# A change to a kernel

A Trainium2 kernel in raw Bass. Each change is traced through the code before it is run; then its result is given, and at the end why.

## The inputs

From the reference program:

~~~python
D_MODEL = 1024
BATCH = 1
SEQ = 512
DEPTH = 2
GRID_W = 64
CTX_LEN = 256
HEAD_DIM = 64
ROPE_BASE = 10000.0
EPS = 1e-6
NEG_INF = -1e30
ATTN_SCALE = HEAD_DIM ** -0.5
Q_BLOCK = 128
CHUNK = 128
A_GROUPS = 4
A_GROUP_DIM = 128
A_WIDTH = A_GROUPS * A_GROUP_DIM
B_HEADS = 4
B_QK_WIDTH = 2 * B_HEADS * HEAD_DIM
B_V_DIM = 2 * HEAD_DIM
B_V_WIDTH = B_HEADS * B_V_DIM
KV_START = 2 * A_WIDTH + B_QK_WIDTH
EVEN_IN = 2 * A_WIDTH + 2 * B_QK_WIDTH + B_V_WIDTH
EVEN_OUT = A_WIDTH + B_V_WIDTH
C_HEADS = 16
C_KV_HEADS = 4
C_GROUP = C_HEADS // C_KV_HEADS
WINDOW = 128
C_Q_WIDTH = C_HEADS * HEAD_DIM
C_KV_WIDTH = C_KV_HEADS * HEAD_DIM
C_IN = C_Q_WIDTH + 2 * C_KV_WIDTH
FFN_HIDDEN = ((8 * D_MODEL + 3 * 256 - 1) // (3 * 256)) * 256
N_EVEN = (DEPTH + 1) // 2
N_ODD = DEPTH // 2
ALPHA = (2 * DEPTH) ** 0.25
BETA = (8 * DEPTH) ** -0.25
LN_EPS = 1e-6
D_FF = ((math.ceil(8 * D_MODEL / 3) + 255) // 256) * 256
RWKV_HEAD = 64
D_A = 3 * D_MODEL // 4
H_A = D_A // RWKV_HEAD
def setup_inputs(seed=0):
    out = dict(first_inputs(seed))
    for name, value in second_inputs(seed + 1).items():
        if name != "x":
            out[name + "_2"] = value
    return out
def setup_inputs(seed=0):
    import zlib
    import numpy as np
    out = dict(_drawn_inputs(seed))
    spreads = {}
    factors = {'norm1_g': 8.0,
     'norm2_g': 6.718,
     'sgu_b': 3.604,
     'diff_lq1': 200.0,
     'diff_lk1': 4.423,
     'diff_lq2': 4.447,
     'diff_subln_g': 8.0,
     'odd_sink': 8.0,
     'final_g': 2.812,
     'ctx_2': 14.806,
     'ada_b_2': 5.44,
     'ev_w2_2': 8.0,
     'ev_a0_2': 8.0,
     'ev_a2_2': 6.339,
     'ev_k_k_2': 170.932,
     'ev_k_a_2': 6.936,
     'ev_r_k_2': 3.054,
     'ev_lnx_g_2': 200.0,
     'ev_lnx_b_2': 200.0,
     'ev_pool_scale_2': 37.187,
     'od_rpb_2': 64.0}
    for name, (base, spread) in spreads.items():
        noise = np.random.default_rng([zlib.crc32(name.encode()), seed]).standard_normal(out[name].shape)
        drawn = base * np.exp(spread * noise) if base else spread * noise
        out[name] = __import__('jax').numpy.asarray(drawn.astype(out[name].dtype))
    for name, factor in factors.items():
        out[name] = (out[name] * factor).astype(out[name].dtype)
    return out
~~~

## The kernel

This version passes the check below. Parts that the changes do not touch are left out, as marked.

~~~python
import math
from contextlib import ExitStack
import concourse.bass as bass
from concourse import mybir
F32 = mybir.dt.float32
F32R = mybir.dt.float32r
ALU = mybir.AluOpType
ACT = mybir.ActivationFunctionType
AX = mybir.AxisListType
P = 128
D = 1024
KC = D // P
LAT, CTX = 512, 256
TOK = LAT + CTX
# ... lines 15 to 75 left out
class Feed:
# ... lines 77 to 83 left out
        for _, n, pattern in plan:
# ... lines 85 to 87 left out
    def count(self, stage, j):
        _, _, pattern = self.plan[stage]
        slot = pattern[j][0]
        before = self.base[stage][slot] + sum(1 for e in pattern[:j] if e[0] == slot)
        return slot, before, sum(1 for e in pattern if e[0] == slot)
    def issue(self, sp, stage, i, ahead=None, only=None):
        for j, (slot, src, mul, off) in enumerate(self.plan[stage][2]):
            if only is not None and j != only:
                continue
            slot, before, per = self.count(stage, j)
# ... lines 98 to 119 left out
    def wait(self, pe, i, j):
        slot, before, per = self.count(self.at, j)
        pe.wait_ge(self.landed[slot], 16 * per * i + 16 * (before + 1))
        return slot
    def done(self, matmul, j):
        matmul.then_inc(self.used[self.count(self.at, j)[0]], 1)
    def wait_done(self, eng, i, j):
        slot, before, per = self.count(self.at, j)
        eng.wait_ge(self.used[slot], per * i + before + 1)
class Split:
    def __init__(self, k, st, slots, width=KC * P):
# ... lines 131 to 138 left out
    def write_high(self, act, i, j, base=0):
        feed = self.k.feed
        slot, before, per = feed.count(feed.at, j)
# ... lines 142 to 145 left out
    def write_low(self, pool, i, j, base=0):
        feed = self.k.feed
        slot, before, per = feed.count(feed.at, j)
# ... lines 149 to 152 left out
    def wait(self, pe, i, j):
        feed = self.k.feed
        slot, before, per = feed.count(feed.at, j)
# ... lines 156 to 159 left out
    def products_of(self, pe, dst, weights, values, first=True, last=True):
# ... lines 161 to 164 left out
class ModulationProducts:
# ... lines 166 to 193 left out
    def turn(self, pe, bank, at, rows, n):
        return pe.matmul(bank[:, bass.ds(at, 2)], rows[:, n * P:(n + 1) * P], self.pick[:, :], start=True, stop=True)
class SideModulation:
    def __init__(self, k, st, names, groups=6 * D // 512, bank=6, at=0):
# ... lines 198 to 201 left out
        self.bank, self.acc = k.ps[:, bank, at:at + 8 * groups], k.ps[:, 7, :]
# ... lines 203 to 234 left out
    def turn(self, pe, group):
# ... lines 236 to 238 left out
        for n in range(4):
            mm = self.products.turn(pe, self.bank, 8 * group + 2 * n, self.rows, n)
        mm.then_inc(self.turned, 1)
    def finish(self, dve, dst, bias):
        dve.wait_ge(self.turned, self.groups)
        both = self.bank.rearrange("p (n s) -> p n s", s=2)
# ... lines 245 to 250 left out
def program(nc, io, out):
# ... lines 252 to 255 left out
    with ExitStack() as ctx:
# ... lines 257 to 262 left out
        k.ones = sb("ones", [P, P])
        k.eps = sb("eps", [P, 2])
        k.ps = ctx.enter_context(nc.psum_tensor("ps", [P, 8, 512], F32))
# ... lines 266 to 283 left out
        with mixer(k, True, TOK, (4, TOK, 4, 512)):
# ... lines 285 to 290 left out
        with channel_mixer(k):
            feed_forward(k, TOK, 5, True, lambda st: rms_stream(k, st, TOK, "ffn", 0), ("c", "cc"), col(k, "ada_b", 48, 48))
        with mixer(k, True, 0, (8, LAT, 2, 256)):
            project_in(k, "window_in", WINDOW_WORK, 6, LAT, rope=True,
                       stream=lambda st: rms_stream(k, st, TOK, "mixer", 1, bank=4))
# ... lines 296 to 299 left out
        with channel_mixer(k):
            feed_forward(k, LAT, 5, True, lambda st: rms_stream(k, st, LAT, "ffn", 1), ("c2", "cc2"), col(k, "ada_b2", 0, 48))
        with mixer(k, True, TOK, lora=True):
# ... lines 303 to 308 left out
        project_out(k, TOK, 2, False, restore=True)
        with channel_mixer(k):
            feed_forward(k, TOK, 5, False, lambda st: layer_stream(k, st, TOK, "ffn", 0), ("c2", "cc2"), col(k, "ada_b2", 48, 48))
        with mixer(k, True, 0, (8, LAT + 64, 8, 1024)):
            project_in(k, "neighbour_in", NEIGHBOUR_WORK, 5, LAT, more=lambda sp: load_column_mask(k, sp),
                       stream=lambda st: layer_stream(k, st, TOK, "mixer", 1, by_columns=True, bank=4, r=3, root_stays=True,
                                                      squares=k.v[:, 0:3, :].rearrange("p t w -> p (t w)").rearrange("p (c t) -> p c t", c=4)))
# ... lines 316 to 323 left out
class mixer:
# ... lines 325 to 344 left out
class channel_mixer(mixer):
# ... lines 346 to 350 left out
def stream_buffers(k, stack, split):
    new = lambda name, dt: stack.enter_context(k.nc.sbuf_tensor(f"{name}{k.stage_no}", [P, KC, TOK], dt))
    k.split = split
    k.hn = (new("hn_high", F32R), new("hn_low", F32R)) if split else new("hn", F32)
def entry_tiles(work):
    return [tile for kind, tiles, *_ in work for tile in tiles]
# ... lines 357 to 386 left out
        out(io["od_out"]), *ffn(io["ffn_g3"], io["ffn_u3"], io["ffn_d3"]),
    ]
def side_plan(io):
    late = ("late", 8, [(s, io["ada0"], 4, 16 + s) for s in range(SIDE)])
    return [late] + [part for w in ("ada1", "ada2", "ada3") for h in range(2) for part in (
        ("first", 1, [(s % SIDE, io[w], 0, 24 * h + s) for s in range(4)]),
        ("up", HALF // 2, [(s % SIDE, io[w], 4, 24 * h + 4 + s) for s in range(4)]))]
def col(k, name, at=0, n=1):
    a = COL[name][0] + at
    return k.small[:, a:a + n]
def region(k, r, n=TOK):
    return k.psf[:, 1024 * r:1024 * r + n]
def load_inputs(k):
    with Stage(k, "load") as st:
        @st.block.sync
        def _(sp):
            for dst, src in ((k.small[:, :], k.io["small"]), (k.h[:, :, :], k.io["h0"])):
                sp.dma_start(dst, src).then_inc(k.setup_sem, 16)
            k.feed.issue(sp, 0, 0, ahead=True)
            sp.wait_ge(k.setup_sem, 32)
        @st.block.vector
        def _(dve):
            dve.memset(k.ones[:, :], 1.0)
            dve.memset(k.eps[:, 0:1], EPS)
            dve.memset(k.eps[:, 1:2], GN_EPS)
def store(k, out):
    with Stage(k, "store") as st:
        @st.block.sync
        def _(sp):
            sp.dma_start(out, k.h[:, :, 0:LAT]).then_inc(k.out_sem, 16)
            sp.wait_ge(k.out_sem, 16)
def modulation(k, c, cc, bias):
    feed = k.feed
    GROUPS = 4
    with ExitStack() as k.tmp, Stage(k, "modulation") as st:
        products = ModulationProducts(k, st, (c, cc))
# ... lines 423 to 429 stand in the diff
        def _(sp):
            products.load(sp)
            feed.program(sp)
        @st.block.gpsimd
        def _(pool):
            st.clear_last(pool)
        @st.block.scalar
        def _(act):
            products.scalar(act)
            act.sem_inc(loaded, KC)
            for c in range(KC):
                sums.scalar(act, c)
            norm.scalar(act)
        @st.block.tensor
        def _(pe):
            def turn(g):
                pe.wait_ge(rows_copied, g + 1)
                for n in range(4):
                    mm = products.turn(pe, outs, 8 * g + 2 * n, rows[:, g % 2, :], n)
                mm.then_inc(turned, 1)
            pe.wait_ge(products.vec_ready, 1)
            for g in range(GROUPS):
                if g >= 2:
                    pe.wait_ge(rows_copied, g - 1)
                for j in range(RING):
                    slot = feed.wait(pe, g, j)
                    for c_ in range(KC):
                        mm = products.product(pe, acc[:, g % 2, j * P:(j + 1) * P], c_, k.ring[:, slot, c_ * P:(c_ + 1) * P])
                    feed.done(mm, j)
                if g == 1:
                    pe.wait_ge(products.pick_ready, 1)
                if g > 0:
                    turn(g - 1)
                if g < 2:
                    for c_ in range(4 * g, 4 * g + 4):
                        sums.tensor(pe, c_)
# ... lines 466 to 480 left out
            both = outs.rearrange("p (n s) -> p n s", s=2)
            for s in range(2):
                dve.tensor_tensor(k.mod[:, 0:4 * GROUPS, s], both[:, :, s], col(k, bias, 0, 4 * GROUPS), ALU.add)
    feed.at += 1
def pad_bias(k, sp, zeros):
    sp.dma_start(k.padded.rearrange("(p r) c -> p r c", p=120),
                 zeros[0:120, 0:PADW].unsqueeze(1).to_broadcast([120, 2, PADW])).then_inc(k.bias_sem, 16)
    sp.wait_ge(k.bias_sem, 16)
    left = GRID_W - 16
    sp.dma_start(k.padded[:, left:left + DCOL], k.io["rpb"]).then_inc(k.bias_sem, 16)
    sp.wait_ge(k.bias_sem, 32)
def place_bias(k, sp, c):
    left = GRID_W - 16
    padded = k.padded.rearrange("(h r) c -> h r c", h=16)
    for half in range(2):
        for r in range(8):
            dst = k.bias_table[:, half, r, c, :, :]
            sp.dma_start(dst, padded[:, 7 - r:15 - r, left + 7 - 8 * half - c:left + 39 - 8 * half - c]).then_inc(k.bias_sem, 16)
def quarter_sums(k, pe, bank, values, q, first, last):
    for i in range(4):
        mm = pe.matmul(k.ps[32 * i:32 * i + 32, bank, 0:q], k.ones[:, 0:32], values[:, q * i:q * (i + 1)], start=first, stop=last)
    return mm
class StreamSums:
    def __init__(self, k, st, tokens, bank, updated, base, squares=None):
        self.k, self.tokens, self.bank, self.updated, self.base, self.sq = k, tokens, bank, updated, base, squares
        self.squared, self.summed = st.sem("stream_squared"), st.sem("stream_summed")
    def scalar(self, act, c):
        act.wait_ge(self.updated, self.base + c + 1)
        if c >= len(self.sq):
            act.wait_ge(self.summed, c - len(self.sq) + 1)
        act.activation(self.sq[c % len(self.sq)], self.k.h[:, c, 0:self.tokens], ACT.Square).then_inc(self.squared, 1)
    def tensor(self, pe, c):
        if self.sq:
            pe.wait_ge(self.squared, c + 1)
            values = self.sq[c % len(self.sq)]
        else:
# ... lines 517 to 522 stand in the diff
        self.pick, self.picks_ready = st.sb("pick", [P, 4, P], F32R), st.sem("picks_ready")
        self.factor = st.sb("factor", [P, self.q])
        self.high, self.low = st.sb("factor_high", [P, self.q], F32R), st.sb("factor_low", [P, self.q], F32R)
    def build(self, act):
        act.activation(self.pick[:, :, :], self.k.ones[:, :].unsqueeze(1).to_broadcast([P, 4, P]), ACT.Copy, scale=0.0)
        act.drain()
        for i in range(4):
            rows = slice(32 * i, 32 * i + 32)
            ins = act.activation(self.pick[rows, i, :], self.k.ones[rows, :], ACT.Copy, scale=1.0 / 32)
        ins.then_inc(self.picks_ready, 1)
    def add(self, pe, bank, values, first, last):
        return quarter_sums(self.k, pe, bank, values, self.q, first, last)
    def total(self, bank):
        return self.k.ps[:, bank, 0:self.q]
    def split(self, dve):
        dve.drain()
        dve.tensor_scalar(self.high[:, :], self.factor[:, :], 1.0, None, ALU.mult)
        dve.drain()
        return dve.tensor_tensor(self.low[:, :], self.factor[:, :], self.high[:, :].bitcast(F32), ALU.subtract)
    def spread(self, pe, dst):
        pe.wait_ge(self.picks_ready, 1)
        for i in range(4):
            edges = [self.q * i] + [e for e in (512,) if self.q * i < e < self.q * (i + 1)] + [self.q * (i + 1)]
            for a, b in zip(edges, edges[1:]):
                cols = slice(a - self.q * i, b - self.q * i)
                pe.matmul(dst[:, a:b], self.pick[:, i, :], self.high[:, cols], start=True, stop=False)
                mm = pe.matmul(dst[:, a:b], self.pick[:, i, :], self.low[:, cols], start=False, stop=True)
        return mm
def by_groups(x):
# ... lines 552 to 559 stand in the diff
        self.sums = None if rooted else TokenSums(k, st, self.normed)
        self.sq = st.sb("norm_sq", [P, 4, TOK]) if squares is None else squares
        self.gains, self.shifts = st.sb("norm_gains", [P, KC, 2]), st.sb("norm_shifts", [P, KC, 2])
        self.bank, self.root = bank, region(k, r, self.normed)
        self.squared, self.summed = st.sem("norm_squared"), st.sem("norm_summed")
        self.var_ready, self.root_ready = st.sem("norm_var_ready"), st.sem("norm_root_ready")
        self.split_ready, self.spread, self.scaled = st.sem("norm_root_split"), st.sem("norm_root_spread"), st.sem("norm_stream_scaled")
        self.high_ready, self.low_ready, self.low_pool = st.sem("norm_stream_high"), st.sem("norm_stream_low"), st.sem("norm_low_pool")
        self.by_pool = () if by_columns else (2, 4, 6)
        if offset is not None:
            self.mean_split, self.mean_spread = st.sem("norm_mean_split"), st.sem("norm_mean_spread")
            self.centred = st.sem("norm_centred")
        if kept:
            self.kept_root = self.root if root_stays else st.sb("kept_root", [P, self.normed])[:, :]
            self.keeps = st.sb("kept", [P, 2, KC])
            self.root_stays, self.keep_done = root_stays, st.sem("norm_stream_kept")
        if context:
            self.landed = st.sem("norm_context_landed")
    def load(self, sp):
        if self.context:
            sp.dma_start(self.k.h[:, :, LAT:TOK], self.k.io["ctx2"]).then_inc(self.landed, 16)
    def wait(self, pe, c):
        if c in self.by_pool:
            pe.wait_ge(self.low_pool, self.by_pool.index(c) + 1)
        else:
            pe.wait_ge(self.low_ready, c + 1 - sum(1 for e in self.by_pool if e < c))
    def after_split(self, pool):
        pool.wait_ge(self.split_ready, 1)
    def gpsimd(self, pool, only=None):
        k, n = self.k, self.tokens
        for c in self.by_pool if only is None else (only,):
            pool.wait_ge(self.high_ready, c + 1)
            pool.tensor_tensor(k.hn[1][:, c, 0:n], self.sq[:, c % 4, 0:n], k.hn[0][:, c, 0:n].bitcast(F32),
                               ALU.subtract).then_inc(self.low_pool, 1)
    def tensor(self, pe):
        n = self.normed
        if self.offset is not None:
            pe.wait_ge(self.mean_split, 1)
            self.sums.spread(pe, self.root).then_inc(self.mean_spread, 1)
# ... lines 599 to 604 stand in the diff
        n = self.normed
        for c in range(KC):
            act.wait_ge(self.centred, c + 1)
            if c >= 4:
                act.wait_ge(self.summed, c - 3)
            act.activation(self.sq[:, c % 4, 0:n], self.k.h[:, c, 0:n], ACT.Square).then_inc(self.squared, 1)
    def scalar(self, act):
        if self.offset is not None:
            self.sums.build(act)
            self.squares(act)
        self.roots(act)
        if self.offset is None:
            self.sums.build(act)
    def roots(self, act):
        act.wait_ge(self.var_ready, 1)
        act.activation(self.sums.factor[:, :], self.sums.factor[:, :], ACT.Sqrt).then_inc(self.root_ready, 1)
    def high(self, act, chunks=range(KC)):
        k = self.k
        for c in chunks:
            act.wait_ge(self.scaled, c + 1)
            if self.by_columns and c >= 2:
                act.wait_ge(self.low_ready, c - 1)
            for a, b, s in spans(self.tokens):
                src = self.sq[:, self.slot(c), a:b]
                dst = self.sq[:, 2 + c % 2, a:b] if self.by_columns else src if c in self.by_pool else k.hn[0][:, c, a:b]
                pieces = [(dst, src)]
                if self.by_columns and a == 0:
                    grid, groups = dst.rearrange("p (j r c) -> p j r c", r=8, c=8), by_groups(src)
                    pieces = [(grid[:, 0, :, :], groups[:, 7, :, :]), (grid[:, 1:8, :, :], groups[:, 0:7, :, :])]
                for to, part in pieces:
                    ins = act.activation(to, part, ACT.Identity, bias=self.shifts[:, c, s:s + 1])
            if self.by_columns or c in self.by_pool:
                act.drain()
                slot = 2 + c % 2 if self.by_columns else c % 4
                ins = act.activation(k.hn[0][:, c, 0:self.tokens], self.sq[:, slot, 0:self.tokens], ACT.Copy)
            ins.then_inc(self.high_ready, 1)
    def slot(self, c):
        return c % 2 if self.by_columns else c % 4
    def low(self, dve, c):
        k = self.k
        dve.wait_ge(self.high_ready, c + 1)
        if self.by_columns:
            n = self.tokens
            dve.tensor_tensor(k.hn[1][:, c, 0:n], self.sq[:, 2 + c % 2, 0:n], k.hn[0][:, c, 0:n].bitcast(F32),
                              ALU.subtract).then_inc(self.low_ready, 1)
            return
        for a, b, s in spans(self.tokens):
            ins = dve.scalar_tensor_tensor(out=k.hn[1][:, c, a:b], in0=self.sq[:, c % 4, a:b], scalar=self.shifts[:, c, s:s + 1],
                                           in1=k.hn[0][:, c, a:b].bitcast(F32), op0=ALU.add, op1=ALU.subtract)
        ins.then_inc(self.low_ready, 1)
    def scale(self, dve, c):
# ... lines 656 to 659 left out
        for a, b, s in spans(self.tokens):
# ... lines 661 to 663 left out
            else:
                ins = dve.scalar_tensor_tensor(out=dst, in0=src, scalar=gain, in1=self.root[:, a:b], op0=ALU.mult, op1=ALU.mult)
        ins.then_inc(self.scaled, 1)
    def centre(self, dve):
        n, sums = self.normed, self.sums
        dve.tensor_scalar(sums.factor[:, :], sums.total(self.bank), -1.0 / D, None, ALU.mult)
        sums.split(dve).then_inc(self.mean_split, 1)
        dve.wait_ge(self.mean_spread, 1)
        for c in range(KC):
            dve.tensor_tensor(self.k.h[:, c, 0:n], self.k.h[:, c, 0:n], self.root, ALU.add).then_inc(self.centred, 1)
    def vector(self, dve, weights=None):
# ... lines 675 to 677 left out
        if self.rooted:
# ... lines 679 to 684 left out
    def factor(self, dve, meanwhile=None):
        sums = self.sums
        dve.tensor_scalar(sums.factor[:, :], sums.total(self.bank), 1.0 / D, EPS, ALU.mult, ALU.add).then_inc(self.var_ready, 1)
# ... lines 688 to 709 left out
            dve.tensor_scalar(self.keeps[:, 0, :], self.gain, ALPHA, None, ALU.mult)
            if self.offset is not None:
                dve.tensor_scalar(self.keeps[:, 1, :], self.offset, ALPHA, None, ALU.mult)
    def apply(self, dve):
        dve.drain()
        if self.context:
            dve.wait_ge(self.landed, 16)
        if not self.rooted:
            dve.wait_ge(self.spread, 1)
        self.scale(dve, 0)
        for c in range(1, KC):
            self.scale(dve, c)
            if c - 1 not in self.by_pool:
                self.low(dve, c - 1)
        self.low(dve, KC - 1)
        if self.kept and not self.root_stays:
            dve.tensor_copy(self.kept_root, self.root)
            dve.drain()
    def keep(self, dve):
        k, n = self.k, self.normed
        for c in range(KC):
            dve.scalar_tensor_tensor(out=k.h[:, c, 0:n], in0=k.h[:, c, 0:n], scalar=self.keeps[:, 0, c:c + 1],
                                     in1=self.kept_root, op0=ALU.mult, op1=ALU.mult)
        dve.drain()
        if self.context:
            ins = dve.tensor_scalar(k.h[:, :, n:TOK], k.h[:, :, n:TOK], ALPHA, None, ALU.mult)
        for c in range(KC if self.offset is not None else 0):
            ins = dve.tensor_scalar(k.h[:, c, 0:n], k.h[:, c, 0:n], self.keeps[:, 1, c:c + 1], None, ALU.add)
        ins.then_inc(self.keep_done, 1)
        dve.drain()
def rms_stream(k, st, tokens, which, layer, **more):
    scale_at, shift_at, gain = (1, 0, "norm1") if which == "mixer" else (4, 3, "norm2")
    return NormedStream(k, st, tokens, scale_at, shift_at, col(k, gain, layer * KC, KC), **more)
def layer_stream(k, st, tokens, which, n, **more):
    scale_at, shift_at = (1, 0) if which == "mixer" else (4, 3)
# ... lines 745 to 750 stand in the diff
                norm.wait(pe, step)
            elif step < KC:
                pe.wait_ge(norm.high_ready, step + 1)
            for n, (e, dst, tokens) in enumerate(tiles):
                c = step - LAG * n
                if not 0 <= c < KC:
                    continue
                if c == 0 and low:
                    split.wait(pe, 0, e)
                elif c == 0:
                    pe.wait_ge(split.high_ready, e + 1)
                slot, cols = e % split.slots, slice(c * P, (c + 1) * P)
                for a, b, _ in spans(tokens):
                    high, values = split.high[:, slot, cols], k.hn[0][:, c, a:b]
                    if low:
                        pe.matmul(dst[:, a:b], split.low[:, slot, cols], values, start=False, stop=False)
                        mm = pe.matmul(dst[:, a:b], high, k.hn[1][:, c, a:b], start=False, stop=c == KC - 1)
                    else:
                        pe.matmul(dst[:, a:b], high, values, start=c == 0, stop=False)
                if c == KC - 1 and low:
                    mm.then_inc(split.products, 1)
def layer_norm(k, tokens, which, bank):
    with ExitStack() as k.tmp, Stage(k, "layernorm") as st:
        sums = TokenSums(k, st, tokens)
        sq = st.sb("sq", [P, 4, TOK])
        mean_split, mean_spread, centred = st.sem("mean_split"), st.sem("mean_spread"), st.sem("centred")
        squared, summed, var_ready, root_ready = st.sem("squared"), st.sem("summed"), st.sem("var_ready"), st.sem("root_ready")
        split_ready, spread, scaled = st.sem("split_ready"), st.sem("spread"), st.sem("scaled")
        mean, rstd = region(k, 1, tokens), region(k, 3, tokens)
        g, b = col(k, "ln_g", which * KC, KC), col(k, "ln_b", which * KC, KC)
        @st.block.gpsimd
        def _(pool):
            st.clear_last(pool)
        @st.block.tensor
        def _(pe):
# ... lines 786 to 806 left out
        def _(dve):
            dve.tensor_scalar(sums.factor[:, :], sums.total(bank), -1.0 / D, None, ALU.mult)
# ... lines 809 to 820 left out
def tile_products(k, pe, i, j, dst, src, tokens, split=None, chunks=range(KC), first=True, last=True, between=None):
    slot = split.wait(pe, i, j) if split else k.feed.wait(pe, i, j)
    for a, b, _ in spans(tokens):
# ... lines 824 to 839 left out
    for a, b, _ in spans(tokens):
# ... lines 841 to 844 left out
    for a, b, _ in spans(tokens):
# ... lines 846 to 864 left out
def project_out(k, tokens, gate_at, squares, restore=False):
    with ExitStack() as k.tmp, Stage(k, "project") as st:
        split, table = Split(k, st, 2), st.sb("table", [P, 1])
        mixed = st.sb("mixed_high", [P, KC, tokens], F32R), st.sb("mixed_low", [P, KC, tokens], F32R)
        high_ready, low_ready = st.sem("mixed_high_ready"), st.sem("mixed_low_ready")
        updated, restored = st.sem("stream_updated"), st.sem("stream_restored")
        sq = st.sb("sq", [P, 2, tokens]) if squares else None
        sums = StreamSums(k, st, tokens, 6, updated, 0, [sq[:, 0, :], sq[:, 1, :]] if squares else None)
        @st.block.sync
        def _(sp):
            if restore:
                sp.dma_start(k.h[:, :, :], k.saved_h).then_inc(restored, 16)
            k.feed.program(sp)
        @st.block.gpsimd
        def _(pool):
            st.clear_last(pool)
            pool.wait_ge(low_ready, KC)
            for n in range(1, KC):
                split.write_low(pool, n // 4, n % 4)
        @st.block.scalar
        def _(act):
            split.write_high(act, 0, 0)
            for c in range(KC):
                act.activation(mixed[0][:, c, :], k.mo[:, c, 0:tokens], ACT.Copy).then_inc(high_ready, 1)
                if c == 3:
                    split.write_high(act, 0, 1)
            act.activation(table[:, :], k.eps[:, 0:1], ACT.Sqrt)
            for n in range(KC):
                if n + 2 < KC:
                    split.write_high(act, (n + 2) // 4, (n + 2) % 4)
                if squares:
                    sums.scalar(act, n)
        @st.block.tensor
        def _(pe):
            def first_tile(c, weights, values):
                for a, b, _ in spans(tokens):
                    mm = pe.matmul(region(k, 0)[:, a:b], weights[:, 0, c * P:(c + 1) * P], values[:, c, a:b],
                                   start=c == 0 and weights is split.high and values is mixed[0],
# ... lines 903 to 908 stand in the diff
                first_tile(c, split.high, mixed[0])
                if c == 1:
                    split.wait(pe, 0, 0)
                if c:
                    first_tile(c - 1, split.low, mixed[0])
            first_tile(KC - 1, split.low, mixed[0])
            for c in range(KC):
                pe.wait_ge(low_ready, c + 1)
                mm = first_tile(c, split.high, mixed[1])
            mm.then_inc(split.products, 1)
            for n in range(1, KC):
                i, j = divmod(n, 4)
                if n >= 3:
                    pe.wait_ge(updated, n - 2)
                tile_products(k, pe, i, j, region(k, n % 3, tokens), mixed, tokens, split)
                sums.tensor(pe, n - 1)
            sums.tensor(pe, KC - 1)
        @st.block.vector
        def _(dve):
            split.write_low(dve, 0, 0)
            for c in range(KC):
                dve.wait_ge(high_ready, c + 1)
                dve.tensor_tensor(mixed[1][:, c, :], k.mo[:, c, 0:tokens], mixed[0][:, c, :].bitcast(F32),
                                  ALU.subtract).then_inc(low_ready, 1)
            if restore:
                dve.wait_ge(restored, 16)
            for n in range(KC):
                split.wait_done(dve, n // 4, n % 4)
                residual(k, dve, tokens, gate_at, n, n % 3).then_inc(updated, 1)
    k.feed.at += 1
    k.mo_stack.close()
def residual(k, dve, tokens, gate_at, n, r):
    for a, b, s in spans(tokens):
        hs = k.h[:, bass.ds(n, 1), a:b].rearrange("p a t -> p (a t)")
        ins = dve.scalar_tensor_tensor(out=hs, in0=region(k, r)[:, a:b], scalar=k.mod[:, bass.ds(n + gate_at * KC, 1), s],
                                       in1=hs, op0=ALU.mult, op1=ALU.add)
    return ins
def feed_forward(k, tokens, gate_at, squares, stream, next_c=None, next_bias=None):
    feed, side = k.feed, k.side
    FIRST, UP, DOWN = 2, 4 * (HALF // 2), 8
    with ExitStack() as k.tmp, Stage(k, "feed") as st:
# ... lines 950 to 955 left out
        gate, whole = st.sb("gate", [P, tokens])[:, :], region(k, 2, tokens)
# ... lines 957 to 961 left out
        sums = StreamSums(k, st, tokens, 4, y_free, 10, [gate] if squares else None)
        GATE, UPR = region(k, 0, tokens), region(k, 1, tokens)
# ... lines 964 to 996 left out
        def _(pe):
            split.start(pe)
            for h in range(2):
                (first, _), (up, _), (down, _) = sections(h)
                def chunk(i, p, n):
                    pe.wait_ge(gated, n + (HALF * h + 1))
                    tile_products(k, pe, i, 2 * p, GATE, k.hn, tokens, split)
                    pe.wait_ge(multiplied, n + (HALF * h + 1))
                    tile_products(k, pe, i, 2 * p + 1, UPR, k.hn, tokens, split)
# ... lines 1006 to 1037 left out
                for n in range(1, DOWN):
                    pe.wait_ge(y_free, 8 * h + n + 1)
                    tile_products(k, pe, n // 4, n % 4, region(k, n % 2, tokens), hid, tokens, split, chunks=range(HALF))
# ... lines 1041 to 1046 left out
        def _(act):
            act.sem_inc(gated, 1)
            for h in range(2):
# ... lines 1050 to 1081 left out
                for n in range(DOWN):
                    if n + 1 < DOWN:
                        split.write_high(act, (n + 1) // 4, (n + 1) % 4, e2)
                    if h and squares:
# ... lines 1086 to 1138 left out
def project_in(k, name, work, slots, q_tokens, rope=False, more=None, stream=None):
    feed = k.feed
    T = TOK // P
    entries, at = [], 0
    for _, tiles, _ in work:
        entries.append(at)
        at += len(tiles)
    features = [n for n, (kind, *_) in enumerate(work) if kind != "v"]
    ranks = {n: f for f, n in enumerate(features)}
    with ExitStack() as k.tmp, Stage(k, name) as st:
        split = Split(k, st, slots)
        norm = stream(st) if stream else None
# ... lines 1151 to 1178 left out
        def _(pe):
# ... lines 1180 to 1188 left out
            if norm:
                norm.tensor(pe)
                early_products(k, pe, norm, split, [(entries[n], region(k, n), place(n)[1]) for n in range(2)])
            tokens_done = 0
            for n, (kind, tiles, _) in enumerate(work):
                if kind == "v":
                    for e in range(len(tiles)):
                        split.wait(pe, 0, entries[n] + e)
                    first = entries[n] % slots
                    for t in range(T):
# ... lines 1199 to 1202 left out
                        mm = wide_token_products(k, pe, k.ps[:, 4 + tokens_done % 2, 0:P * len(tiles)], k.hn, t,
                                                 slice(first, first + len(tiles)), split)
                        if t < T - 1:
                            mm.then_inc(values_done, 1)
                        else:
                            mm.then_inc(split.products, len(tiles))
                        tokens_done += 1
                else:
# ... lines 1211 to 1214 left out
                    if n == 0 and not norm:
                        first_tile_products(k, pe, region(k, f % 2, tokens), k.hn, tokens, split)
                    elif not (norm and n < 2):
                        tile_products(k, pe, 0, entries[n], region(k, f % 2, tokens), k.hn, tokens, split)
# ... lines 1219 to 1223 left out
        def _(act):
# ... lines 1225 to 1235 left out
            for n, (kind, tiles, first) in enumerate(work):
                last = entries[n] + len(tiles) - 1
                if kind == "v":
                    if norm and norm.kept and not groups:
                        act.wait_ge(norm.keep_done, 1)
                    for t in range(T):
# ... lines 1242 to 1245 left out
                        bank = 4 + (groups * T + t) % 2
                        act.activation(k.v[:, t, P * first:P * (first + len(tiles))], k.ps[:, bank, 0:P * len(tiles)],
# ... lines 1248 to 1250 left out
                else:
# ... lines 1252 to 1254 left out
                    src, again = region(k, ranks[n] % 2, tokens), dst.shape[1] - tokens
# ... lines 1256 to 1278 left out
class PairAttention:
# ... lines 1280 to 1299 left out
    def score_area(self, n, s):
        return self.k.ps[:, 2 * s + n % 2, :] if self.narrow else region(self.k, s)
    def turn_area(self, n, s):
        width = P * len(self.steps[n]["blocks"])
        return self.k.ps[:, 4 + s, 0:width] if self.narrow else region(self.k, 2, width)
    def tensor(self, pe):
        k, steps = self.k, self.steps
        before = 2 if self.narrow else 1
# ... lines 1308 to 1329 left out
        def values(n):
# ... lines 1331 to 1334 left out
            tiles = step["values"]
            for b, (tile, rows) in enumerate(tiles):
                for s in range(2):
                    mm = pe.matmul(self.out(step["pair"])[64 * s:64 * s + 64, step["cols"]], tile[rows, 64 * s:64 * s + 64],
                                   self.turned[rows, n % 2, s, b * P:(b + 1) * P], start=b == 0, stop=b == len(tiles) - 1)
# ... lines 1340 to 1401 left out
        dst, src = self.k.mo[:, pair, :], self.out(pair)
# ... lines 1403 to 1405 left out
def gating_mlp(k):
    nc, feed = k.nc, k.feed
    T, G = TOK // P, 4
    with Stage(k, "gating") as st:
        split = Split(k, st, 5)
        norm = rms_stream(k, st, TOK, "mixer", 0, rooted=True, r=3, squares=k.mo[:, 0:4, :])
# ... lines 1412 to 1439 left out
        def _(pe):
            def gates(g):
                if g >= 2:
                    pe.wait_ge(u_ready, g - 1)
                tile_products(k, pe, 0, ENTRY[g], region(k, U_REGION[g]), k.hn, TOK, split)
            def mix(g):
# ... lines 1446 to 1448 left out
                for t in range(T):
                    mm = pe.matmul(region(k, MIX_REGION[g])[:, t * P:(t + 1) * P], v[:, t, g * P:(g + 1) * P], wst[:, g, :],
# ... lines 1451 to 1453 left out
            early_products(k, pe, norm, split, [(ENTRY[0], region(k, U_REGION[0]), TOK)])
            for e in range(1, 5):
                split.wait(pe, 0, e)
            for t in range(T):
                if t >= 4:
                    pe.wait_ge(v_ready, t - 3)
                wide_token_products(k, pe, k.ps[:, t % 4, :], k.hn, t, slice(1, 5), split).then_inc(v_done, 1)
# ... lines 1461 to 1470 left out
        def _(act):
            def gelu_u(g):
                split.wait_done(act, 0, ENTRY[g])
                act.activation(u[:, g, :], region(k, U_REGION[g]), ACT.Gelu).then_inc(u_ready, 1)
# ... lines 1475 to 1494 left out
        def _(dve):
# ... lines 1496 to 1513 left out
            for g in range(G):
# ... lines 1515 to 1517 left out
                dve.tensor_tensor(mo.rearrange("p (t c) -> p t c", t=T), region(k, MIX_REGION[g]).rearrange("p (t c) -> p t c", t=T),
                                  bias.unsqueeze(1).to_broadcast([P, T, P]), ALU.add)
# ... lines 1520 to 1523 left out
def diff_attention(k):
    H, T = 4, TOK // P
    N = H * T
    FIRST = 2 * KC
    with Stage(k, "diff") as st:
# ... lines 1529 to 1542 left out
        squares, scale = st.sb("squares", [P, N]), st.sb("scale", [P, N])
# ... lines 1544 to 1572 left out
        def _(pe):
            def scores(n):
# ... lines 1575 to 1579 left out
                for at, (a, b) in enumerate(u["keys"]):
                    for s in range(2):
                        half = slice(64 * s, 64 * s + 64)
                        mm = pe.matmul(region(k, s)[:, a - u["off"]:b - u["off"]], k.q[half, u["h"], u["t"] * P:(u["t"] + 1) * P],
# ... lines 1584 to 1586 left out
            def turn(n):
# ... lines 1588 to 1590 left out
                for b in range(units[n]["n"] // P):
                    cols = slice(b * P, (b + 1) * P)
                    mm = pe.transpose(region(k, 2)[:, cols], mixed[:, n % 2, cols], ident[:, :])
                mm.then_inc(turn_done, 1)
            def values(n):
# ... lines 1596 to 1599 left out
                tiles = range(u["off"] // P, T)
                for b, tile in enumerate(tiles):
                    mm = pe.matmul(out_area, turned[:, n % 2, b * P:(b + 1) * P],
                                   k.v[:, tile, u["h"] * P:(u["h"] + 1) * P], start=b == 0, stop=b == len(tiles) - 1)
# ... lines 1604 to 1618 left out
            for h in range(H):
# ... lines 1620 to 1622 left out
                for t in range(T):
                    mm = pe.transpose(region(k, h % 2)[:, t * P:(t + 1) * P], o[:, T * h + t, :], ident[:, :])
                mm.then_inc(head_turned, 1)
        @st.block.scalar
        def _(act):
# ... lines 1628 to 1635 left out
            def copy(n):
# ... lines 1637 to 1639 left out
                act.activation(turned[:, n % 2, 0:units[n]["n"]], region(k, 2, units[n]["n"]), ACT.Copy).then_inc(turned_ready, 1)
# ... lines 1641 to 1653 left out
            for h in range(H):
                act.wait_ge(head_turned, h + 1)
                act.activation(k.mo[:, 4 + h, :], region(k, h % 2), ACT.Copy, scale=gain[:, :]).then_inc(head_read, 1)
        @st.block.vector
        def _(dve):
            def maxima(n):
                u = units[n]
                for s in range(2):
# ... lines 1662 to 1664 left out
                    dve.tensor_tensor_reduce(scores_out[:, s, 0:u["n"]], region(k, s, u["n"]), none[:, 0:u["n"]], -1.0, HUGE,
# ... lines 1666 to 1683 left out
            def add_squares(h):
                dve.wait_ge(squared, h + 1)
                dve.tensor_reduce(squares[:, T * h:T * (h + 1)], osq[:, :, :], AX.X, ALU.add).then_inc(squares_read, 1)
# ... lines 1687 to 1719 left out
            dve.scalar_tensor_tensor(out=scale[:, :], in0=squares[:, :], scalar=1.0 / P, in1=scale[:, :],
# ... lines 1721 to 1724 left out
            for h in range(H):
                part = o[:, T * h:T * (h + 1), :]
                dve.tensor_tensor(part, part, scale[:, T * h:T * (h + 1)].unsqueeze(2).to_broadcast([P, T, P]),
                                  ALU.mult).then_inc(scaled, 1)
    side.at += 1
def window_attention(k):
    with Stage(k, "window") as st:
# ... lines 1732 to 1735 left out
        for pair in range(8):
            kc = pair // 4
            for t in range(4):
# ... lines 1739 to 1741 left out
                tiles = ([t - 1] if left else []) + [t, 4, 5]
                n = left + P + CTX
                if t < 3:
                    parts.append((n, n + P, key[:, (t + 1) * P:(t + 2) * P]))
                    tiles.append(t + 1)
                    n += P
                steps.append(dict(n=n, pair=pair, first=t == 0, cols=slice(t * P, (t + 1) * P), parts=parts,
                                  q=k.q[:, pair, t * P:(t + 1) * P], blocks=range(0, n, P),
                                  values=[(k.v[:, tile, P * kc:P * (kc + 1)], slice(0, P)) for tile in tiles],
                                  mask=mask[:, (0 if left else P):(0 if left else P) + n]))
        att = PairAttention(k, st, steps, 640, 1)
        N = len(steps)
# ... lines 1754 to 1804 left out
def neighbourhood_attention(k):
    LEFT = {0: [(128, 256), (64, 128)], 1: [(128, 384)], 2: [(256, 512)], 3: [(384, 512), (0, 64)]}
    AT, WIDTH = (256, 0, 0, 448), (192, 256, 256, 192)
    with Stage(k, "neighbour") as st:
# ... lines 1809 to 1828 left out
        N = len(steps)
# ... lines 1830 to 1839 left out
        def _(pool):
            def mask_bias(pair, s):
# ... lines 1842 to 1846 left out
                def add(at, kind, a, b):
                    dst = out[:, at:at + 64 * (b - a)].rearrange("p (j r c) -> p j r c", r=8, c=8)
                    seen = k.column_mask[:, kind, 8 * a:8 * b].rearrange("p (j c) -> p j c", c=8)
                    return pool.tensor_tensor(dst, raw[:, a:b, :, :], seen.unsqueeze(2).to_broadcast([P, b - a, 8, 8]), ALU.add)
# ... lines 1851 to 1909 left out
def lora_and_pooling(k):
    feed = k.feed
    wide_high, wide_low, _ = k.lora
    with Stage(k, "lora") as st:
# ... lines 1914 to 1917 left out
        with ExitStack() as front:
            rest, k.tmp = k.tmp, front
            norm = NormedStream(k, st, TOK, 1, 0, col(k, "final", 0, KC), kept=True, context=True,
                                root_stays=True, bank=4, r=3)
# ... lines 1922 to 1951 left out
        def _(pe):
            split.start(pe)
            norm.tensor(pe)
            early_products(k, pe, norm, split, [(0, region(k, 0), TOK), (1, region(k, 1), TOK)])
            tile_products(k, pe, 0, 2, region(k, 2), k.hn, TOK, split)
            pe.wait_ge(norm.keep_done, 1)
            tile_products(k, pe, 0, 3, region(k, 3), k.hn, TOK, split)
# ... lines 1959 to 1961 left out
            for j in range(2):
                for h in range(2):
                    for a, b, _ in spans(TOK):
                        mm = pe.matmul(region(k, 1 + j)[64 * h:64 * h + 64, a:b], poolw[64 * h:64 * h + 64, j, :],
                                       pooled[64 * h:64 * h + 64, j, a:b], start=True, stop=True)
            mm.then_inc(products, 1)
            tile_products(k, pe, 0, 4, region(k, 0), k.hn, TOK, split)
        @st.block.scalar
        def _(act):
# ... lines 1971 to 1975 left out
            for at, j in enumerate(LORA_ORDER):
                if at == 4:
# ... lines 1978 to 1983 left out
                    for n in range(2):
                        act.activation(k.mo[:, 6 + n, :], region(k, 1 + n), ACT.Identity, scale=col(k, "pool_scale", n))
# ... lines 1986 to 1988 left out
                for a, n, off in (((0, LAT, 1), (LAT, CTX, LAT + 2)) if j < 3 else seqs):
                    dst = raw[:, j, off:off + n] if j < 3 else pads[0][:, j - 3, off:off + n]
                    ins = act.activation(dst, region(k, at % 4)[:, a:a + n], ACT.Copy)
# ... lines 1992 to 2028 left out
QT = TOK // 4
class HeadSums:
# ... lines 2031 to 2045 left out
    def quarters(self, pe, bank, values):
        for q in range(4):
            mm = pe.matmul(self.k.ps[32 * q:32 * q + 32, bank, 0:QT], self.bones[:, 48:80], values[:, QT * q:QT * (q + 1)],
                           start=True, stop=True)
        return mm
    def spread(self, pe, bank, factors):
        for q in range(4):
            mm = pe.matmul(self.k.ps[:, bank + q // 2, QT * (q % 2):QT * (q % 2 + 1)], self.pick[:, q, :], factors[:, :],
                           start=True, stop=True)
        return mm
    def spread_area(self, bank):
        return self.k.ps[:, bank:bank + 2, 0:2 * QT]
def by_halves(x):
    return x.rearrange("p (b n) -> p b n", b=2)
def rwkv_in(k):
# ... lines 2061 to 2063 left out
    with Stage(k, "rwkv_in") as st:
# ... lines 2065 to 2068 left out
        sq, root = st.sb("sq", [P, TOK]), st.sb("root", [P, QT])
# ... lines 2070 to 2073 left out
        rooted, inverted, spread, unit_ready = st.sem("rooted"), st.sem("inverted"), st.sem("spread"), st.sem("unit_ready")
# ... lines 2075 to 2105 left out
        def _(pe):
            def spread_root(i):
                pe.wait_ge(inverted, i + 1)
                sums.spread(pe, 6, root).then_inc(spread, 1)
# ... lines 2110 to 2117 left out
            for i in range(PAIRS):
                for m in range(3):
# ... lines 2120 to 2122 left out
                    if t == 0:
                        first_tile_products(k, pe, region(k, 0), k.hn, TOK, split)
                    elif t == 3 * PAIRS - 1:
                        tile_products(k, pe, 0, t, region(k, t % 3), k.hn, TOK, split, between=lambda: add_squares(PAIRS - 1))
                    else:
                        tile_products(k, pe, 0, t, region(k, t % 3), k.hn, TOK, split)
# ... lines 2129 to 2134 left out
        def _(act):
            def take_root(i):
# ... lines 2137 to 2139 left out
                act.activation(root[:, :], k.ps[:, 6, 0:QT], ACT.Sqrt).then_inc(rooted, 1)
# ... lines 2141 to 2144 left out
            for i in range(PAIRS):
                for m in range(3):
# ... lines 2147 to 2154 left out
                    act.activation(raw[:, m, 1:LAT + 1], region(k, t % 3)[:, 0:LAT], ACT.Copy)
                    act.activation(raw[:, m, LAT + 2:TOK + 2], region(k, t % 3)[:, LAT:TOK], ACT.Copy).then_inc(copied, 1)
# ... lines 2157 to 2168 left out
        def _(dve):
# ... lines 2170 to 2180 left out
            def invert(i):
                dve.wait_ge(rooted, i + 1)
                dve.tensor_scalar(root[:, :], root[:, :], 1e-12, 16.0, ALU.max, ALU.mult)
                dve.drain()
                dve.reciprocal(root[:, :], root[:, :]).then_inc(inverted, 1)
# ... lines 2186 to 2207 left out
def rwkv_pairs(k):
# ... lines 2209 to 2217 left out
    with Stage(k, "rwkv") as st:
# ... lines 2219 to 2230 left out
        spare = k.ring[:, :, :].rearrange("p s w -> p (s w)")
        rec, key, unit, a = (spare[:, TOK * n:TOK * (n + 1)] for n in range(4))
        PADDED = NCH * (RC + 1)
        grow_row, fade_row, decay_row = (spare[:, 4 * TOK + PADDED * n:4 * TOK + PADDED * (n + 1)] for n in range(3))
# ... lines 2235 to 2245 left out
        t1, root = st.sb("t1", [P, TOK]), st.sb("root", [P, QT])
# ... lines 2247 to 2255 left out
        R2, R3 = region(k, 2), region(k, 3)
# ... lines 2257 to 2299 left out
        def _(pool):
# ... lines 2301 to 2305 left out
            def level_mask(i, l, c):
# ... lines 2307 to 2309 left out
                return pool.tensor_tensor(ct[:, d, gs, :], lt[d][:, gs, 0, :],
                                          levels[:, d, l, :].unsqueeze(1).to_broadcast([P, GR, RC]), ALU.mult)
# ... lines 2312 to 2345 left out
            def recur(i):
                j = i + 1
                if j < PAIRS:
                    for c in range(2):
# ... lines 2350 to 2355 left out
                        pool.tensor_tensor(xd[:, d, gs, :], ident2[:, :].unsqueeze(1).to_broadcast([P, GR, RC]), ct[:, d, gs, :],
# ... lines 2357 to 2370 left out
        def _(pe):
# ... lines 2372 to 2430 left out
            def spread_root(e):
                pe.wait_ge(S["rec_ready"], e + 1)
                pe.wait_ge(S["bonus_ready"], e + 1)
                for q in range(4):
                    mm = pe.matmul(k.ps[:, 4 + q // 2, QT * (q % 2):QT * (q % 2 + 1)], sums.pick[:, q, :], root[:, :], start=True, stop=True)
# ... lines 2436 to 2597 left out
        def _(act):
# ... lines 2599 to 2652 left out
            def root_y(e):
                act.wait_ge(S["var_done"], e + 1)
                act.activation(root[:, :], k.ps[:, 4, 0:QT], ACT.Sqrt, scale=256.0 / HEAD, bias=eps[:, 0:1]).then_inc(S["root_ready"], 1)
# ... lines 2656 to 2741 left out
        def _(dve):
# ... lines 2743 to 2746 left out
            def centre(j, d):
                dve.drain()
                middle = fade[:, :, RC // 2]
                dve.tensor_tensor(grow[:, :, :], fade[:, :, :], middle.unsqueeze(2).to_broadcast([P, NCH, RC + 1]),
# ... lines 2751 to 2779 left out
            def first_level(i, c):
                d, gs = COMBOS[c]
                dve.tensor_tensor(x[:, d, gs, :], lt[d][:, gs, 0, :], levels[:, d, 0, :].unsqueeze(1).to_broadcast([P, GR, RC]), ALU.mult)
                dve.drain()
                dve.tensor_tensor(xd[:, d, gs, :], ident2[:, :].unsqueeze(1).to_broadcast([P, GR, RC]), x[:, d, gs, :], ALU.subtract)
# ... lines 2785 to 2804 left out
            def invert_root(e):
                dve.wait_ge(S["root_ready"], e + 1)
                dve.reciprocal(root[:, :], root[:, :]).then_inc(S["rec_ready"], 1)
# ... lines 2808 to 2876 left out
            def triangles(j, w):
                u, d = divmod(w, 2)
                dve.wait_ge(S["l_done"], 12 * j + w + 1)
                dve.tensor_tensor(lt[d][:, 2 * u:2 * u + 2, :, :].rearrange("p n j c -> p (n j c)").rearrange("p (m w) -> p m w", m=4),
                                  k.ps[:, triangle_bank(j, w), :].rearrange("p (m w) -> p m w", m=4),
                                  lmask[:, d, :].unsqueeze(1).to_broadcast([P, 4, 2 * RC]), ALU.mult).then_inc(S["lt_ready"], 1)
# ... lines 2883 to 3016 left out
~~~

## The check

Each version is built for the chip and then run in the instruction-level simulator with its race detector on. The run must end, and the outputs must be finite and agree with the reference within bounds. A version can fail by a data race, a semaphore race, a deadlock, NaN or inf, wrong values, a read of memory that it has not written, or a refusal by the build. The simulator fills memory that was never written with NaN and refuses most reads of bytes that still belong to an earlier tile. The race detector takes semaphore waits and drains, with what follows from them, as order. Queue order serves between TensorE's matmuls and transposes, except in the row-tile case below; on another engine it does not order a compute instruction's write after an earlier compute instruction's read, whatever the distance. It also counts as data races, when nothing orders them, two engines on one PSUM bank and 32-partition quadrant, reads included; two matmuls from different row tiles of one tiling mode into one bank and quadrant; and two Pool instructions in which different Q7 cores both read or both write the same 16 partitions, the cores being counted from each operand's start partition. A wait on an engine's compute instruction covers its earlier compute instructions. Most reads of SBUF or PSUM bytes last written under another tensor's name are refused, padding included.

## Change 1, to the kernel above

~~~diff
--- before.py
+++ after.py
@@ -423,7 +423,7 @@
         rows = st.sb("rows", [P, 2, 512])
         rows_copied, turned, group_read = st.sem("rows_copied"), st.sem("turned"), st.sem("group_read")
         acc, outs = k.ps[:, 0:2, :], k.ps[:, 2, 0:8 * GROUPS]
-        norm = rms_stream(k, st, TOK, "mixer", 0, bank=5, r=3)
+        norm = rms_stream(k, st, TOK, "mixer", 0, bank=5, r=3, occupied=False)
         loaded = st.sem("stream_loaded")
         sums = StreamSums(k, st, TOK, 5, loaded, 0, [norm.sq[:, c, :] for c in range(4)])
         @st.block.sync
@@ -517,6 +517,9 @@
             pe.wait_ge(self.updated, self.base + c + 1)
             values = self.k.h[:, c, 0:self.tokens]
         quarter_sums(self.k, pe, self.bank, values, self.tokens // 4, c == 0, c == KC - 1).then_inc(self.summed, 1)
+def occupy(k, pe, dst, count):
+    for _ in range(count):
+        pe.matmul(dst[:, 0:512], k.hn[0][:, 0, 0:P], k.hn[0][:, 1, 0:512], start=True, stop=True)
 class TokenSums:
     def __init__(self, k, st, tokens):
         self.k, self.n, self.q = k, tokens, tokens // 4
@@ -552,8 +555,8 @@
     return x.rearrange("p (r j c) -> p j r c", r=8, c=8)
 class NormedStream:
     def __init__(self, k, st, tokens, scale_at, shift_at, gain, offset=None, kept=False, context=False, by_columns=False,
-                 squares=None, root_stays=False, rooted=False, bank=6, r=2):
-        self.rooted = rooted
+                 squares=None, root_stays=False, rooted=False, bank=6, r=2, occupied=True):
+        self.rooted, self.occupied = rooted, occupied
         self.k, self.tokens, self.normed = k, tokens, LAT if context else tokens
         self.scale_at, self.shift_at, self.gain, self.offset = scale_at, shift_at, gain, offset
         self.kept, self.context, self.by_columns = kept, context, by_columns
@@ -599,6 +602,8 @@
             for c in range(KC):
                 pe.wait_ge(self.squared, c + 1)
                 self.sums.add(pe, self.bank, self.sq[:, c % 4, 0:n], c == 0, c == KC - 1).then_inc(self.summed, 1)
+        if self.occupied:
+            occupy(self.k, pe, self.root, 12)
         pe.wait_ge(self.split_ready, 1)
         self.sums.spread(pe, self.root).then_inc(self.spread, 1)
     def squares(self, act):
@@ -745,6 +750,8 @@
     return NormedStream(k, st, tokens, scale_at, shift_at, col(k, "ln_g", n * KC, KC), col(k, "ln_b", n * KC, KC), kept=True, **more)
 def early_products(k, pe, norm, split, tiles):
     LAG = 2
+    if norm.occupied:
+        occupy(k, pe, tiles[0][1], 8)
     for step in range(KC + LAG * (len(tiles) - 1)):
         for low in range(2):
             if step < KC and low:
@@ -903,6 +910,7 @@
                                    stop=c == KC - 1 and values is mixed[1])
                 return mm
             split.start(pe)
+            occupy(k, pe, region(k, 0), 12)
             pe.wait_ge(split.high_ready, 1)
             for c in range(KC):
                 pe.wait_ge(high_ready, c + 1)
~~~

### Trace

1. The hunks, in order.
   - `modulation` passes `occupied=False` to its `rms_stream`.
   - A new `occupy(k, pe, dst, count)` issues `count` matmuls. The stationary operand is `k.hn[0][:, 0, 0:P]`, the moving operand `k.hn[0][:, 1, 0:512]`, the target `dst[:, 0:512]`, with start and stop set.
   - `NormedStream.__init__` takes `occupied=True` and stores it.
   - `NormedStream.tensor` calls `occupy(self.k, pe, self.root, 12)` before `split_ready`.
   - `early_products` calls `occupy(k, pe, tiles[0][1], 8)` before its loop.
   - `project_out` calls `occupy(k, pe, region(k, 0), 12)` after `split.start(pe)`.
   - No semaphore, buffer or pool is added.

2. Operand legality of `occupy`. `stream_buffers` makes `hn_high` as F32R `[P, KC, TOK]`, so `k.hn[0][:, 0, 0:128]` is [128, 128] and `k.hn[0][:, 1, 0:512]` is [128, 512], inside TOK = 768. Both operands share one dtype. `dst[:, 0:512]` of a region starts at column 1024*r, a bank boundary, and fills exactly 512 fp32. That is one bank, the limit the Trainium skill's PSUM page gives for one matmul output. The shapes are legal.

3. PSUM use in `NormedStream.tensor`: can the filler overwrite a sum or a root still wanted? With defaults, bank 6 holds the sums and r=2 is banks 4 and 5; with `bank=4, r=3` the sums are in bank 4 and the root in banks 6 and 7. The filler's bank is banks 4 or 6 respectively, never the sums' bank. For a stream with an offset, `centre` reads `self.root` on DVE while adding the mean. The filler follows the loop over c = 0..7 that waits `pe.wait_ge(self.squared, c + 1)`; squared 8 implies `act.wait_ge(self.centred, 8)`, so DVE's last read of root is finished. The root is later rewritten by `spread` with `start=True`. This question closes by `centred`.

4. PSUM use in `early_products` and `project_out`. The target is the first tile's region. The first product of that tile has `start=c == 0`, so the filler's values do not survive in that bank, and TensorE writes land in issue order. What other engines did earlier with the target bank in these stages lies in unprinted lines. On the printed lines the values are discarded harmlessly.

5. The operands: who writes `k.hn[0]` chunks 0 and 1, under that name, before the first `occupy`? The writers in print are in `high(act)`: `k.hn[0][:, c, a:b]` as the activation's target, or the ACT.Copy for c in `by_pool`. Each waits `self.scaled >= c + 1`, which DVE raises in `scale`, inside `apply`. Chunks 0 and 1 are not in (2, 4, 6), so both come from the Identity activation and each raises `high_ready`.

6. The earliest stage is `modulation`. Its ACT body is `products.scalar`, `sums.scalar`, then `norm.scalar(act)`. That last method runs `roots` and `sums.build`, and does not call `high`. So the printed ACT body leaves `hn_high` unwritten, which agrees with `occupied=False` there. PE calls in that stage that are left out can no longer reach `occupy` through that norm.

7. Next comes `gating_mlp`: `norm = rms_stream(k, st, TOK, "mixer", 0, rooted=True, r=3, squares=k.mo[:, 0:4, :])`. No `occupied` is passed, so it is True. PE reaches `early_products(k, pe, norm, split, [(ENTRY[0], region(k, U_REGION[0]), TOK)])`. With one tile the loop has 8 steps. Before step 0, eight matmuls read chunks 0 and 1. The wait on the data, `pe.wait_ge(norm.high_ready, step + 1)`, sits inside the loop: step 0 waits for 1, step 1 for 2, step 7 for 8. Nothing printed in `occupy` waits for 1 or 2 first. Lines just above the call are left out, but a wait placed there for chunk 1 would duplicate step 1's own.

8. Could the stage's ordering still put ACT's writes first? For chunk 0 the path is DVE `scale(0)`, `scaled` 1, ACT Identity over the spans, `high_ready` 1; chunk 1 follows with `high_ready` 2. PE need follow neither. So the first filler matmul reads 128 columns of chunk 0 and 512 of chunk 1 in a tensor that no printed instruction has filled. Those bytes are NaN from the simulator, or were last written under another name.

9. The same reads against the later ACT writes: does ACT wait for PE before writing chunk 0? `high` waits only for `scaled`, and for `low_ready` only when `by_columns`. In the rooted case `apply` skips `dve.wait_ge(self.spread, 1)`. So PE's read and ACT's write are also unordered, a data race as well. The unwritten read comes at the matmul itself; the race needs the later write too.

10. Later places. `stream_buffers` names each pair `f"{name}{k.stage_no}"`, so a new set of buffers is a new tensor. In `project_in` with a stream, `norm.tensor(pe)` runs its 12 filler matmuls before `split_ready`, while `high` for that stage follows `spread`; chunk 0 under the current name has no printed writer yet. `feed_forward` and `lora_and_pooling` use the same class.

11. In `project_out`, `mixed_high` and `mixed_low` are each `[P, KC, tokens]` F32R, the size of `hn_high` where `tokens` is TOK. The final call, `project_out(k, TOK, 2, False, restore=True)`, stands after its `with mixer(..., lora=True)` block has closed. Whether `k.hn` still owns its bytes there depends on `mixer`, which is left out, so nothing rests on it.

12. Weighing. PSUM targets and shapes hold up. The operands do not: the fillers read `hn_high` ahead of the `high_ready` waits that guard it. The first occurrence is in `gating_mlp`, where the printed stages have not written that tensor at all. The read is met at the matmul, ahead of the write that would complete the race. The forecast is refusal for a read of unwritten or foreign bytes, with a data race on the same chunks as the next candidate.

Verdict before the run: it reads memory that it has not written, or goes out of bounds (chance of passing: 4 in 100).

### Result

The version read memory that it had not written, or went out of bounds.

~~~text
RuntimeError: Attempt to read data for sbuf tensor hn_high2 (id: 29) accessed memory that's uninitialized
~~~

## Trying a fix

Steps 7 and 8 found it: `hn_high2` (id 29) is a `stream_buffers` tensor that `occupy` reads ahead of `high_ready`. Filler needs operands complete since `load_inputs`: `k.ones` mends every call together. Step 3 omitted `window_in`, whose sums and root share bank 4, so that filler moves too.

~~~diff
--- before.py
+++ after.py
@@ -519,6 +519,6 @@
         quarter_sums(self.k, pe, self.bank, values, self.tokens // 4, c == 0, c == KC - 1).then_inc(self.summed, 1)
 def occupy(k, pe, dst, count):
-    for _ in range(count):
-        pe.matmul(dst[:, 0:512], k.hn[0][:, 0, 0:P], k.hn[0][:, 1, 0:512], start=True, stop=True)
+    for _ in range(4 * count):
+        pe.matmul(dst[:, 0:P], k.ones[:, :], k.ones[:, :], start=True, stop=True)
 class TokenSums:
     def __init__(self, k, st, tokens):
@@ -604,5 +604,5 @@
                 self.sums.add(pe, self.bank, self.sq[:, c % 4, 0:n], c == 0, c == KC - 1).then_inc(self.summed, 1)
         if self.occupied:
-            occupy(self.k, pe, self.root, 12)
+            occupy(self.k, pe, self.root[:, self.normed - P:self.normed], 12)
         pe.wait_ge(self.split_ready, 1)
         self.sums.spread(pe, self.root).then_inc(self.spread, 1)
~~~

`k.ones` is allocated for the whole program, and no printed line writes it after `load_inputs`. Four 128-column products replace each 512-column one. In `window_in`, `bank=4` with the default `r=2` let the filler overwrite sums before `factor` read them; root columns 640 to 768 lie in bank 5. Every filler is overwritten by a later `start=True`, and no count changes. The remaining risk is a left-out reader of a target bank, which seems small. Chance of passing: 84 in 100.

The patched version passed the check.

The run confirms the two edits together; neither was run alone, nor was a chip. The patch cures the read and adds no wait, so the fillers still run ahead of the stream. It gives up 512-column F32R fillers for 128-column ones on `k.ones`, whose dtype no printed line gives. "no count changes" holds for semaphores only: 12 and 8 matmuls become 48 and 32. No run showed the `window_in` overwrite. Operands need not date from `load_inputs`: they must be written and ordered before each filler, and any later write to them ordered after its read. That `k.ones` is so ordered rests on `Stage`, which is left out.

## Why change 1 failed

The check's rule decides: a matmul may not read memory never written. Before the change, the stream's products stood behind `norm.high_ready`, step by step.

For this read alone only the checker objects. Outside `window_in`, where `factor` may read them as sums, the filler's values are discarded: by the Trainium skill's PSUM page a later `start=True` matmul overwrites rather than adds, and PSUM writes land in issue order. No chip run shows it (not run).

The trace in hindsight. Steps 7 and 8 decided it, and the cause is the real one.

Step 3 is false in "never the sums' bank". In `window_in` the 12 fillers would cover the sums in columns 0 to 191 before `split_ready`, on the printed lines unordered with DVE's read in `factor`. Step 12's "PSUM targets and shapes hold up" inherits this. The patched version writes the root's last 128 columns instead, there in bank 5.

Step 5 is false in "both come from the Identity activation" for the `by_columns` stream, where ACT.Copy writes `k.hn[0]`.

Step 9's race is absent from the patched version, whose fillers read `k.ones`. Steps 4 and 11 left open what left-out lines decide. Step 11's "The final call" is unsupported: lines 316 to 323, which follow that call in `program`, are left out. If the reader is the one in `gating_mlp`, which is likely but not named by the message, the result settles step 7's doubt about an unseen wait above the call.

To carry over. When filler matmuls are placed ahead of a stage's ready-waits, check that their operands are written and ordered by then. Also compute the filler's bank for every argument combination its callers pass, defaults included.
